# A change to a kernel

A Trainium2 kernel in Tile for eight cores. Each change is traced through the code before it is run; then its result is given, and at the end why.

## The inputs

From the reference program:

~~~python
D_MODEL = 2048
BATCH = 1
SEQ = 512
DEPTH = 1
MEM_LEN = 256
ROPE_THETA = 500000.0
EPS = 1e-6
Q_BLOCK = 128
NEG = -1e30
NSA_HEADS = 16
NSA_KV_HEADS = 4
NSA_HPG = NSA_HEADS // NSA_KV_HEADS
NSA_DK = 96
NSA_DV = 64
NSA_ROT = NSA_DK // 4
CMP_BLOCK = 32
CMP_STRIDE = 16
SEL_BLOCK = 64
SEL_TOPK = 16
WINDOW = 512
MLA_HEADS = 16
MLA_NOPE = 64
MLA_ROPE = 32
MLA_DV = 64
MLA_Q_RANK = 512
MLA_KV_RANK = 256
XA_HEADS = 4
XA_DIM = 128
D_FF = 4 * D_MODEL
SPLITS = (NSA_HEADS * NSA_DK,
          NSA_KV_HEADS * NSA_DK, NSA_KV_HEADS * NSA_DV,
          NSA_KV_HEADS * NSA_DK, NSA_KV_HEADS * NSA_DV,
          NSA_KV_HEADS * NSA_DK, NSA_KV_HEADS * NSA_DV,
          NSA_HEADS * 3,
          MLA_Q_RANK, MLA_KV_RANK, MLA_ROPE,
          D_MODEL, D_MODEL)
D_IN = (NSA_HEADS * NSA_DK + 3 * NSA_KV_HEADS * (NSA_DK + NSA_DV) + NSA_HEADS * 3
        + MLA_Q_RANK + MLA_KV_RANK + MLA_ROPE + 2 * D_MODEL)
kernel_name = 'hybrid_nsa_mla_gated_block'
~~~

The reference program's inputs, by name, type and shape, before any split over the cores:

~~~text
x: bfloat16 [1, 512, 2048]
mem: bfloat16 [1, 256, 2048]
g_mix: bfloat16 [1, 2048]
w_in: bfloat16 [1, 2048, 8400]
cmp_pos_k: bfloat16 [1, 32, 96]
cmp_w1_k: bfloat16 [1, 3072, 96]
cmp_w2_k: bfloat16 [1, 96, 96]
cmp_pos_v: bfloat16 [1, 32, 64]
cmp_w1_v: bfloat16 [1, 2048, 64]
cmp_w2_v: bfloat16 [1, 64, 64]
mla_g_q: bfloat16 [1, 512]
mla_w_uq: bfloat16 [1, 512, 1536]
mla_g_kv: bfloat16 [1, 256]
mla_w_uk: bfloat16 [1, 256, 1024]
mla_w_uv: bfloat16 [1, 256, 1024]
w_o_nsa: bfloat16 [1, 1024, 2048]
w_o_mla: bfloat16 [1, 1024, 2048]
w_out: bfloat16 [1, 2048, 2048]
g_xattn: bfloat16 [1, 2048]
g_mem: bfloat16 [1, 2048]
xa_wq: bfloat16 [1, 2048, 512]
xa_wkv: bfloat16 [1, 2048, 1024]
xa_wo: bfloat16 [1, 512, 2048]
g_mlp: bfloat16 [1, 2048]
w_ff1: bfloat16 [1, 2048, 8192]
w_ff2: bfloat16 [1, 8192, 2048]
g_final: bfloat16 [2048]
~~~

## The kernel

This version passes the check below. Parts that the changes do not touch are left out, as marked.

~~~python
import numpy as np
import ml_dtypes
import concourse.bass as bass
from concourse import mybir
BF = mybir.dt.bfloat16
HF = mybir.dt.float16
F32 = mybir.dt.float32
AF = mybir.ActivationFunctionType
ALU = mybir.AluOpType
AX = mybir.AxisListType
C8 = ("core_a", "core_b", "hbm")
EPS = 1e-6
NEG = -1e30
D = 2048
def input_shard_spec():
    return {
# ... lines 17 to 19 left out
        "xa_wq": (None, C8, None),
        "xa_wo": (None, None, C8),
# ... lines 22 to 25 left out
        "w_ff2": (None, C8, None),
# ... lines 27 to 29 left out
def _tables():
    p = np.arange(128)
    bf = []
    ident = np.eye(128, dtype=np.float32)
# ... lines 34 to 36 left out
    for tt in range(4):
# ... lines 38 to 46 left out
    bf = np.concatenate([ident, mask, cmask.reshape(128, 124), w, sel8, ones], 1)
    def rope(dim):
# ... lines 49 to 51 left out
        cc = np.concatenate([c, c], 1).reshape(4, 128, dim).transpose(1, 0, 2)
        ss = np.concatenate([-s, s], 1).reshape(4, 128, dim).transpose(1, 0, 2)
        return cc.reshape(128, -1), ss.reshape(128, -1)
# ... lines 55 to 60 left out
def kernel(tc, ins, outs):
    nc = tc.nc
    V, S, T, SY = nc.vector, nc.scalar, nc.tensor, nc.sync
    out = outs[0]
    pid = nc.partition_id()
    grp = pid // 2
    bft, ft = _tables()
    bfd = nc.inline_tensor(bft, name="ctab_bf")
    fd = nc.inline_tensor(ft, name="ctab_f")
    from contextlib import ExitStack
# ... lines 71 to 86 stand in the diff
            n = 1
            for d in shape:
                n *= d
            e = 2 if dt == F32 else 1
            v = t[0:p, off // 2:off // 2 + n * e]
            if dt != HF:
                v = v.bitcast(dt)
            if len(shape) > 1:
                names = [f"a{i}" for i in range(len(shape))]
                v = v.rearrange("p (" + " ".join(names) + ") -> p " + " ".join(names), **dict(zip(names, shape)))
            return v
        o_all = [P_.tile([128, 8, 2, 256], HF, name=f"oall{h}") for h in range(2)]
        mx_all = [P_.tile([128, 8, 2, 256], HF, name=f"mxall{h}") for h in range(2)]
        h2_all = [P_.tile([128, 8, 516], BF, name=f"h2all{h}") for h in range(2)]
        rs_rcv = [P_.tile([128, 2, 256], BF, name=f"rsrcv{h}") for h in range(2)]
        of = [t[:].rearrange("p a b c -> p (a b c)") for t in o_all]
        mf = [t[:].rearrange("p a b c -> p (a b c)") for t in mx_all]
        hf = [t[:].rearrange("p a b -> p (a b)") for t in h2_all]
        kv_all = [f[:, 0:3840].bitcast(HF).rearrange("p (t r c) -> p t r c", t=2, r=8) for f in hf]
        cg_all = [f[:, 0:3392].bitcast(F32).rearrange("p (t r c) -> p t r c", t=2, r=8) for f in mf]
        q_rcv = [f[:, 0:2064].bitcast(F32).rearrange("p (r c) -> p r c", r=8) for f in of]
        ox_all = [f[:, 2064:3088].rearrange("p (r c) -> p r c", r=8) for f in of]
        oxs = [f[:, 3604:3732] for f in of]
# ... lines 110 to 120 stand in the diff
        xh = sub(R1, 0, [16, 512])
        wg = sub(R1, 16 * KB, [16, 512], BF)
        memT = sub(R1, 0, [16, 256])
# ... lines 124 to 132 stand in the diff
            for d in shape:
                n *= d
# ... lines 135 to 144 stand in the diff
        u = r2([768], F32)
# ... lines 146 to 152 stand in the diff
        mask = cb[:, 128:256]
        cmask = cb[:, 256:380].rearrange("p (t n) -> p t n", t=4)
        wsel = cb[:, 380:620]
        sel8 = cb[0:8, 620:748]
        ones1 = cb[:, 748:749]
# ... lines 158 to 160 left out
        sbt = cf[:, 320:448].rearrange("p (t c) -> p t c", t=4)
        valid = cf[:, 448:449]
        gsum = cf[:, 449:577]
        identh = P_.tile([128, 128], HF, name="identh")
        sg = P_.tile([128, 4, 512], HF, name="sg")
# ... lines 166 to 181 stand in the diff
        gfin = P_.tile([8, 256], BF, name="gfin")
        r2s = P_.tile([128, 4], F32, name="r2s")
        gT = P_.tile([128, 48], F32, name="gT")
        rp = P_.tile([128, 4], F32, name="rp")
        E1s = ExitStack()
        E1 = E1s.enter_context(tc.sbuf_pool(name="early", bufs=1))
        E2 = E1s.enter_context(tc.sbuf_pool(name="early2", bufs=2))
        x = ins["x"][0]
# ... lines 190 to 195 stand in the diff
        w_uk = E1.tile([128, 2, 128], BF, name="w_uk")
        w_uv = E1.tile([128, 2, 128], BF, name="w_uv")
        w2k = E1.tile([96, 96], BF, name="w2k")
        w2v = E1.tile([64, 64], BF, name="w2v")
        pk = E1.tile([32, 96], BF, name="pk")
        pv = E1.tile([32, 64], BF, name="pv")
        xo = E1.tile([128, 4, 256], BF, name="xo")
        ld = SY.dma_start
        def load_x(tt):
            ld(out=xt[tt], in_=x[tt * 128:(tt + 1) * 128, :])
# ... lines 206 to 208 left out
        ld(out=cb[:], in_=bfd[:])
        ld(out=g42[0:16, :], in_=rows(ins["g_mix"][0]))
        load_x(1)
        ld(out=a1a[:, :, 0:240], in_=wcols(pid * 240 + 1536, 240))
        ld(out=a1a[:, :, 240:346], in_=wcols(pid * 106 + 3456, 106))
        load_x(2)
        load_x(3)
        ld(out=g42[16:32, :], in_=rows(ins["g_mem"][0]))
        ld(out=g42[32:34, :], in_=rows(ins["g_xattn"][0]))
        ld(out=g42[34:36, :], in_=rows(ins["g_mlp"][0]))
        ld(out=a1q, in_=wcols(pid * 192, 192))
        ld(out=cf[:], in_=fd[:])
        ld(out=gB[:, 0:512], in_=ins["mla_g_q"][:, :].to_broadcast([128, 512]))
        ld(out=gB[:, 512:768], in_=ins["mla_g_kv"][:, :].to_broadcast([128, 256]))
        ld(out=w_uq[:], in_=ins["mla_w_uq"][0].rearrange("(k p) c -> p k c", p=128))
        ld(out=w_uk[:], in_=ins["mla_w_uk"][0].rearrange("(k p) c -> p k c", p=128))
        ld(out=w_uv[:], in_=ins["mla_w_uv"][0].rearrange("(k p) c -> p k c", p=128))
        ld(out=pk[:], in_=ins["cmp_pos_k"][0])
        ld(out=pv[:], in_=ins["cmp_pos_v"][0])
        ld(out=w2k[:], in_=ins["cmp_w2_k"][0])
        ld(out=w2v[:], in_=ins["cmp_w2_v"][0])
# ... lines 230 to 241 stand in the diff
            cc.wait_inc(s, 16, acquire=[acq])
        V.tensor_copy(identh[:], ident)
        onesf = E1.tile([128, 128], F32, name="onesf")
        V.memset(onesf[:], 1.0)
        rb = E1.tile([128, 512], F32, name="rb")
        tp = tps(BF)
        T.transpose(tp[:, 0:16], g42[0:16, :], ident[0:16, 0:16])
        V.tensor_copy(gT[:, 0:16], tp[:, 0:16])
# ... lines 250 to 263 left out
        def rms_rows(t, n, junk):
            ss = SM.tile([128, 1], F32, tag="ss", name="ss")
            S.activation(junk, t.bitcast(BF), AF.Square, accum_out=ss[:])
            r = SM.tile([128, 1], F32, tag="rs", name="rs")
            V.tensor_scalar(r[:], ss[:], n * EPS, None, ALU.add)
            rsqrt(r[:], 1)
            return r
# ... lines 271 to 278 stand in the diff
                V.tensor_tensor(dst[:, b * 8:b * 8 + nv, col0:col0 + 128], tv[:, 0:nv, :],
                                gT[:, gcol + b * 8:gcol + b * 8 + nv].unsqueeze(2).to_broadcast([128, nv, 128]), ALU.mult)
                for k in range(nv, 8):
                    S.activation(dst[:, b * 8 + k, col0:col0 + 128], tv[:, k, :], AF.Identity,
                                 scale=gT[:, gcol + b * 8 + k:gcol + b * 8 + k + 1])
        def rope(x3, c3, s3, half, shape):
            ta = E2.tile(shape, F32, tag="ropea", name="ropea")
            tb = E2.tile(shape, F32, tag="ropeb", name="ropeb")
            V.tensor_tensor(ta[:], x3, c3, ALU.mult)
            V.tensor_tensor(tb[:, :, :, 0:half], x3[:, :, :, half:2 * half], s3[:, :, :, 0:half], ALU.mult)
            V.tensor_tensor(tb[:, :, :, half:2 * half], x3[:, :, :, 0:half], s3[:, :, :, half:2 * half], ALU.mult)
# ... lines 290 to 296 stand in the diff
            p2 = SM.tile([128, 1], F32, tag="p2", name="p2")
            V.tensor_scalar(p2[:].bitcast(I32), r[:].bitcast(I32), 23, 23, ALU.arith_shift_right, ALU.arith_shift_left)
            V.tensor_scalar(xt[tt], xt[tt], p2[:], None, ALU.mult)
            ip = SM.tile([128, 1], F32, tag="ip2", name="ip2")
            V.tensor_scalar(ip[:].bitcast(I32), p2[:].bitcast(I32), -1.0, float(0x7F000000), ALU.mult, ALU.add)
            V.tensor_scalar(rp[:, tt:tt + 1], r[:], ip[:], None, ALU.mult)
        def x_stage(h):
# ... lines 304 to 306 left out
            for b in range(4):
                tp = tps(BF)
                tv = tp[:].rearrange("p (k t c) -> p k t c", k=4, t=2)
                for t in range(2):
                    for k in range(4):
                        T.transpose(tv[:, k, t, :], xt[2 * h + t][:, (b * 4 + k) * 128:(b * 4 + k + 1) * 128], ident)
                for k in range(4):
                    kk_ = b * 4 + k
                    gk = gT[:, kk_:kk_ + 1]
                    S.activation(xh[:, kk_, hs], tp[:, k * 256:(k + 1) * 256], AF.Identity, scale=gk)
                    V.scalar_tensor_tensor(xl[:, kk_, hs], tp[:, k * 256:(k + 1) * 256], gk, xh[:, kk_, hs], ALU.mult, ALU.subtract)
# ... lines 318 to 324 stand in the diff
                S.activation(cgs[h][:, t, :], ps[:, 240:346], AF.Identity, scale=rp[:, tt:tt + 1])
                V.tensor_scalar(kvs[h][:, t, :], ps[:, 0:240], rp[:, tt:tt + 1], None, ALU.mult)
            send(cg_all[h], cgs[h], cg_all[h], repeat="R p t c -> S p t R c")
# ... lines 328 to 337 stand in the diff
                V.tensor_scalar(qn[:, t], ps[:, 0:192].rearrange("p (h c) -> p h c", h=2), rp[:, tt:tt + 1], SC, ALU.mult, ALU.mult)
# ... lines 339 to 347 stand in the diff
                    T.transpose(tv[:, hh, t, :], qn16[:, t, hh, :], identh[:])
            S.copy(qT[:, :, h * 256:(h + 1) * 256], tp[0:96, 0:512].rearrange("p (h c) -> p h c", h=2))
        kT = E1.tile([96, 2, 512], HF, name="kT")
        vv = E1.tile([128, 4, 3, 64], HF, name="vv")
        vm = E1.tile([128, 4, 128], HF, name="vm")
        kp = E1.tile([96, 2, 512], HF, name="kp")
        vp = E1.tile([64, 2, 512], HF, name="vp")
        gsg = E1.tile([128, 4, 2, 3], F32, name="gsg")
        posT = E1.tile([96, 64], F32, name="posT")
        kccT = E1.tile([96, 31], HF, name="kccT")
        vcc = [E1.tile([16, 64], HF, name=f"vcc{h}") for h in range(2)]
        def mla_prep(h):
# ... lines 360 to 362 left out
            for t in range(2):
                junk = u.bitcast(BF)
                S.activation(junk[:, 0:512], cv[:, t, 48:560], AF.Square, accum_out=ssq[:, 0, t:t + 1])
                S.activation(junk[:, 512:768], cv[:, t, 560:816], AF.Square, accum_out=ssq[:, 1, t:t + 1])
# ... lines 367 to 369 left out
            S.activation(gsg[:, 2 * h:2 * h + 2, :, :].rearrange("p t h c -> p t (h c)"), cv[:, :, bass.ds(pid * 6, 6)], AF.Tanh, scale=0.5)
# ... lines 371 to 374 left out
            V.tensor_tensor(krn[:, 1, :, 64:96], krf[:, :, 0, :], krn[:, 0, :, 64:96], ALU.subtract)
            for t in range(2):
                tt = 2 * h + t
                V.scalar_tensor_tensor(u[:, 0:512], cv[:, t, 48:560], rq[:, 0, t:t + 1], gB[:, 0:512], ALU.mult, ALU.mult)
                V.scalar_tensor_tensor(u[:, 512:768], cv[:, t, 560:816], rq[:, 1, t:t + 1], gB[:, 512:768], ALU.mult, ALU.mult)
# ... lines 380 to 386 stand in the diff
                    T.transpose(tp[0:96, 768:896], krn[:, e, t, :], identh[:])
                    (V.tensor_copy if e else S.copy)(cT[e][:, :, t * 128:(t + 1) * 128], tv)
                    V.tensor_copy(kmT[e][64:96, :, tt * 128:(tt + 1) * 128], tp[64:96, 768:896].unsqueeze(1).to_broadcast([32, 2, 128]))
            hs = slice(h * 256, (h + 1) * 256)
            ps = acc()
# ... lines 392 to 396 left out
            S.copy(kmT[0][0:64, :, hs], pv2)
            V.tensor_tensor(kmT[1][0:64, :, hs], pv2, kmT[0][0:64, :, hs], ALU.subtract)
            for t in range(2):
                tt = 2 * h + t
                ps = acc()
# ... lines 402 to 405 left out
                ps = acc()
                for k in range(2):
                    T.matmul(ps[:, 0:128], cT[0][:, 4 + k, t * 128:(t + 1) * 128], w_uv[:, k, :], start=(k == 0), stop=(k == 1))
                S.copy(vm[:, tt, :], ps[:, 0:128])
            rope(qmf[:, :, :, 64:96], cbt[:, 2 * h:2 * h + 2, :].unsqueeze(2).to_broadcast([128, 2, 2, 32]),
# ... lines 411 to 417 stand in the diff
                    for hh in range(2):
                        T.transpose(tv[:, e, hh, t, :], qmn[:, e, t, hh, :], identh[:])
            S.copy(qmT[0][:, :, hs], tp[0:96, 0:512].rearrange("p (h c) -> p h c", h=2))
            V.tensor_copy(qmT[1][:, :, hs], tp[0:96, 512:1024].rearrange("p (h c) -> p h c", h=2))
        def nsa_prep(h):
            kvv = kv_all[h].rearrange("p t r c -> p t (r c)")
            kk = E2.tile([128, 2, 3, 96], HF, tag="kk", name="kk")
            for t in range(2):
                src = kvv[:, t, :].rearrange("p (k c) -> p k c", k=3)
                V.tensor_copy(kk[:, t, :, :], src[:, :, bass.ds(grp * 96, 96)])
                V.tensor_copy(vv[:, 2 * h + t, :, :], src[:, :, bass.ds(grp * 64 + 384, 64)])
# ... lines 429 to 435 stand in the diff
                    T.transpose(tv[:, kd, t, :], kk[:, t, kd, :], identh[:])
            for t in range(2):
                T.transpose(tp[0:64, 768 + t * 128:896 + t * 128], vv[:, 2 * h + t, 0, :], identh[:])
            S.copy(kT[:, :, hs], tp[0:96, 256:768].rearrange("p (k c) -> p k c", k=2))
            for i in range(2):
                V.tensor_tensor(kp[:, i, hs].rearrange("p (n j) -> p n j", j=16), tp[0:96, 0:256].rearrange("p (n j) -> p n j", j=16),
                                posT[:, i * 16:(i + 1) * 16].unsqueeze(1).to_broadcast([96, 16, 16]), ALU.add)
                V.tensor_tensor(vp[:, i, hs].rearrange("p (n j) -> p n j", j=16), tp[0:64, 768:1024].rearrange("p (n j) -> p n j", j=16),
                                posT[0:64, 32 + i * 16:32 + (i + 1) * 16].unsqueeze(1).to_broadcast([64, 16, 16]), ALU.add)
# ... lines 445 to 447 left out
        def attn(tt, hh, kind):
            nk = tt + 1
            qs_ = slice(tt * 128, (tt + 1) * 128)
            if kind == 2:
                terms = [(qmT[0][:, hh, qs_], kmT[0][:, hh, :]), (qmT[1][:, hh, qs_], kmT[0][:, hh, :]), (qmT[0][:, hh, qs_], kmT[1][:, hh, :])]
            else:
                terms = [(qT[:, hh, qs_], kT[:, kind, :])]
            s = psS.tile([128, 512], F32, tag="s", name="s")
# ... lines 456 to 458 left out
            T.matmul(s[:, tt * 128:nk * 128], ident, mask, start=False, stop=True)
            nm = SM.tile([128, 1], F32, tag="nm", name="nm")
            V.tensor_reduce(nm[:], s[:, 0:nk * 128], AX.X, ALU.max, negate=True)
            p = E2.tile([128, 512], HF, tag="p", name="p")
            j = kind + 1 if kind < 2 else 3
            S.activation(p[:, 0:nk * 128], s[:, 0:nk * 128], AF.Exp, bias=nm[:], accum_out=sums[tt][:, j, hh:hh + 1])
            tp = tps()
            for k in range(nk):
                T.transpose(tp[:, k * 128:(k + 1) * 128], p[:, k * 128:(k + 1) * 128], identh[:])
            pt = E2.tile([128, 512], HF, tag="pt", name="pt")
            ptc[0] += 1
            (V.tensor_copy if ptc[0] % 2 else S.copy)(pt[:, 0:nk * 128], tp[:, 0:nk * 128])
# ... lines 471 to 474 left out
        def compress(h):
            n0, nb = (0, 15) if h == 0 else (15, 16)
            for (pt, w1, n, outp) in ((kp, w1k, 96, "k"), (vp, w1v, 64, "v")):
                ps = acc()
# ... lines 479 to 484 left out
                g = E2.tile([96, 16], HF, tag="gg", name="gg")
# ... lines 486 to 490 left out
                S.activation(u_, u_, AF.Tanh, scale=0.7978845608028654)
                V.scalar_tensor_tensor(g_, u_, 1.0, xs_, ALU.add, ALU.mult)
                ps2 = acc()
# ... lines 494 to 499 left out
        def cmp_attn(tt, hh):
            nb = 15 if tt < 2 else 31
            s = psS.tile([128, 512], F32, tag="s", name="s")
            T.matmul(s[:, 0:nb], qT[:, hh, tt * 128:(tt + 1) * 128], kccT[:, 0:nb], start=True, stop=False)
            T.matmul(s[:, 0:nb], ident, cmask[:, tt, 0:nb], start=False, stop=True)
            nm = SM.tile([128, 1], F32, tag="nm", name="nm")
            V.tensor_reduce(nm[:], s[:, 0:nb], AX.X, ALU.max, negate=True)
            p = E2.tile([128, 32], HF, tag="pc", name="pc")
            S.activation(p[:, 0:nb], s[:, 0:nb], AF.Exp, bias=nm[:], accum_out=sums[tt][:, 0, hh:hh + 1])
            tp = tps()
            T.transpose(tp[0:15, 0:128], p[:, 0:15], identh[:])
            pt = E2.tile([16, 256], HF, tag="ptc", name="ptc")
# ... lines 512 to 519 left out
        def start_tt(tt):
            sums[tt] = P_.tile([128, 4, 2], F32, name=f"sums{tt}")
            ops_[tt] = psO.tile([128, 4, 2, 64], F32, tag="o", name="o")
        def combine(tt):
            rs = SM.tile([128, 4, 2], F32, tag="rsum", name="rsum")
            V.reciprocal(rs[:], sums[tt][:])
            for hh in range(2):
                g = gsg[:, tt, hh, :]
                gt = SM.tile([128, 3], F32, tag="gt", name="gt")
                V.tensor_scalar(gt[:], g, 0.5, 0.5, ALU.mult, ALU.add)
# ... lines 530 to 536 stand in the diff
            V.tensor_tensor(on[:, 0, :], tmp[:, 0, :], tmp[:, 2, :], ALU.add)
            V.tensor_copy(on[:, 1, :], tmp[:, 3, :])
            tp = tps()
            for i in range(2):
                T.transpose(tp[:, i * 128:(i + 1) * 128], on[:, i, :], identh[:])
            h, t = tt // 2, tt % 2
            S.copy(oT[h][:, :, t * 128:(t + 1) * 128], tp[:, 0:256].rearrange("p (i c) -> p i c", i=2))
        def attention(tt):
            start_tt(tt)
            for kind in (2, 0, 1):
                for hh in range(2):
                    attn(tt, hh, kind)
            for hh in range(2):
                cmp_attn(tt, hh)
# ... lines 551 to 560 stand in the diff
            for m in range(2):
                ld(out=memt[m].bitcast(BF), in_=ins["mem"][0, m * 128:(m + 1) * 128, :])
            wkvd = ins["xa_wkv"][0]
            ld(out=wkv[:, :, 0:128], in_=wkvd[:, bass.ds(grp * 128, 128)].rearrange("(k p) c -> p k c", p=128))
            ld(out=wkv[:, :, 128:256], in_=wkvd[:, bass.ds(grp * 128 + 512, 128)].rearrange("(k p) c -> p k c", p=128))
            mfl = memT.rearrange("p k c -> p (k c)")
# ... lines 567 to 578 stand in the diff
            for i in range(4):
                ld(out=wf1[:, i * 4:(i + 1) * 4, :], in_=ins["w_ff1"][0][i * 512:(i + 1) * 512, :].rearrange("(k p) c -> p k c", p=128))
        def proj(h):
            hs = slice(h * 256, (h + 1) * 256)
            for m in range(2):
                ps = acc()
# ... lines 585 to 591 stand in the diff
                V.tensor_tensor(mxs[h][:, m, :], t1, t2, ALU.add)
            send(mx_all[h][:], mxs[h], mx_all[h][:], repeat="R p i c -> S p R i c")
        HH = W2
        def partial_ss(src, dstps):
            sq = HH.tile([128, 2, 256], BF, tag="sqb", name="sq")
            S.activation(sq[:], src, AF.Square)
# ... lines 598 to 605 left out
        def outq(h):
            hs = slice(h * 256, (h + 1) * 256)
            ps = acc()
            for m in range(2):
# ... lines 610 to 617 stand in the diff
            V.tensor_tensor(hg[:, 1], hgf[:], hg[:, 0], ALU.subtract)
            pss = acc()
            partial_ss(hT[:, :, hs], pss)
            V.tensor_copy(qs[h][:, :, 128].rearrange("p (d q) -> p d q", q=2), pss[:, 0:2].unsqueeze(1).to_broadcast([128, 4, 2]))
            for i in range(2):
                ps = acc()
                for j in range(2):
                    hd = 2 * i + j
                    for m in range(2):
                        for e in range(2):
                            T.matmul(ps[:, j * 256:(j + 1) * 256], w_xq[:, m, hd * 128:(hd + 1) * 128], hg[:, e, m, :], start=(m + e == 0), stop=(m + e == 2))
                (V.tensor_copy if i else S.copy)(qs[h][:, 4 * i:4 * i + 4, 0:128], ps[:].rearrange("p (s c) -> p s c", s=4))
            send(q_rcv[h], qs[h], q_rcv[h], rearrange="R p S c -> S p R c")
        def xattn(h):
            qf = SM.tile([128, 129], F32, tag="qf", name="qf")
            V.tensor_reduce(qf[:], q_rcv[h].rearrange("p r c -> p c r"), AX.X, ALU.add)
            ss = qf[:, 128:129]
            qx = SM.tile([128, 2, 128], BF, tag="qx", name="qx")
# ... lines 636 to 642 stand in the diff
            V.tensor_scalar(rx[:], ss, 1.0 / D, EPS, ALU.mult, ALU.add)
            rsqrt(rx[:], 1)
            nm = SM.tile([128, 1], F32, tag="nm", name="nm")
            V.tensor_reduce(nm[:], s[:, 0:256], AX.X, ALU.max, negate=True)
            V.tensor_tensor(nm[:], nm[:], rx[:], ALU.mult)
            p = W2.tile([128, 256], HF, tag="sqb", name="px")
            sm = SM.tile([128, 1], F32, tag="smx", name="smx")
# ... lines 650 to 661 stand in the diff
            send(ox_all[h], oxs[h], ox_all[h], repeat="R p c -> S p R c")
        def xout(h):
            hs = slice(h * 256, (h + 1) * 256)
            ps = acc()
            for m in range(2):
                for k in range(4):
                    T.matmul(ps[:, m * 256:(m + 1) * 256], w_xo[:, k, m * 128:(m + 1) * 128],
                             ox_all[h][:, 2 * k:2 * k + 2, :].rearrange("p q c -> p (q c)"), start=(k == 0), stop=(k == 3))
            V.tensor_tensor(hT[:, :, hs], ps[:].rearrange("p (m c) -> p m c", m=2), hT[:, :, hs], ALU.add)
            for m in range(2):
                V.tensor_scalar(h2s[h][:, m * 256:(m + 1) * 256], hT[:, m, hs], gT[:, 34 + m:35 + m], None, ALU.mult)
            pss = acc()
            partial_ss(hT[:, :, hs], pss)
            V.tensor_copy(h2s[h][:, 512:516].rearrange("p (t o) -> p t o", t=2), split_hl(pss))
# ... lines 676 to 682 stand in the diff
            S.copy(rss[:], tp[:, 0:512].rearrange("p (t c) -> p t c", t=2))
            send(rs_rcv[h][:], rss[:], rs_rcv[h][:], rearrange="R (S a) t c -> S (R a) t c", sizes={"a": 16})
        with nc.named_scope("x_stage0"):
            x_stage(0)
        with nc.named_scope("a1_stage0"):
            a1_stage(0)
        with nc.named_scope("x_stage1"):
# ... lines 690 to 722 stand in the diff
            attention(0)
        with nc.named_scope("attention1"):
            attention(1)
        send(o_all[0][:], oT[0][:], o_all[0][:], repeat="R p i c -> S p R i c")
        with nc.named_scope("nsa_prep1"):
            nsa_prep(1)
        with nc.named_scope("mla_prep1"):
# ... lines 730 to 742 stand in the diff
            memory()
        with nc.named_scope("outq0"):
            outq(0)
        with nc.named_scope("attention2"):
# ... lines 747 to 766 stand in the diff
            V.tensor_reduce(ssr[:], h2_all[h][:, :, 512:516].rearrange("p r (t o) -> p t r o", t=2), AX.XY, ALU.add)
# ... lines 768 to 774 stand in the diff
                S.activation(rl[:], ps[:, 0:256], AF.Relu)
                V.tensor_tensor(y[:, f, hs], rl[:], rl[:], ALU.mult)
# ... lines 777 to 792 stand in the diff
            xattn(1)
        with nc.named_scope("xout1"):
            xout(1)
        with nc.named_scope("ff10"):
# ... lines 797 to 807 left out
        for tt in range(4):
            h, t = tt // 2, tt % 2
            ps = acc()
            T.matmul(ps[:, 0:256], ident, rs_rcv[h][:, t, :], start=True, stop=False)
            for c in range(8):
                T.matmul(ps[:, 0:256], wsel[:, 112 - 16 * c:240 - 16 * c], ff_rcv[tt][:, c * 256:(c + 1) * 256], start=False, stop=(c == 7))
            junk = L.tile([128, 256], BF, tag="junkf", name="junkf")
            ss = SM.tile([128, 1], F32, tag="ssf", name="ssf")
            S.activation(junk[:], ps[:, 0:256], AF.Square, accum_out=ss[:])
            ps2 = acc()
            T.matmul(ps2[:, 0:1], gsum, ss[:], start=True, stop=True)
# ... lines 819 to 827 left out
~~~

## The check

Each version is built for the chip and then run in the instruction-level simulator with its race detector on. The run must end, and the outputs must be finite and agree with the reference within bounds. A version can fail by a data race, a semaphore race, a deadlock, NaN or inf, wrong values, a read of memory that it has not written, or a refusal by the build. The simulator fills memory that was never written with NaN and refuses most reads of bytes that still belong to an earlier tile. Tile gives a tile its slot at its first write; tiles of one tag take their slots in the order in which the code first writes them, while other ready work may be reordered; a deadlock over slots is found when the kernel is built.

## Change 1, to the kernel above

~~~diff
--- before.py
+++ after.py
@@ -71,16 +71,24 @@
     st = ExitStack()
     with st:
         P_ = st.enter_context(tc.sbuf_pool(name="persist", bufs=1))
+        W1 = st.enter_context(tc.sbuf_pool(name="work1", bufs=1))
         W2 = st.enter_context(tc.sbuf_pool(name="work2", bufs=2))
         SM = st.enter_context(tc.sbuf_pool(name="small", bufs=4))
         psA = st.enter_context(tc.psum_pool(name="psA", bufs=2))
         psS = st.enter_context(tc.psum_pool(name="psS", bufs=2))
         psT = st.enter_context(tc.psum_pool(name="psT", bufs=2))
-        psO = st.enter_context(tc.psum_pool(name="psO", bufs=2))
+        psO = st.enter_context(tc.psum_pool(name="psO", bufs=1))
+        psF = st.enter_context(tc.psum_pool(name="psF", bufs=1))
         I32 = mybir.dt.int32
         SC = 96.0 ** -0.5
         def acc():
             return psA.tile([128, 512], F32, tag="acc", name="acc")
+        def accS():
+            return psS.tile([128, 512], F32, tag="s", name="s")
+        def fil():
+            return psF.tile([128, 512], F32, tag="f", name="f")
+        def as16(t, dt=HF):
+            return t[:].bitcast(dt)
         def tps(dt=HF):
             return psT.tile([128, 1024], dt, tag="tp", name="tp")
         def sub(t, off, shape, dt=HF, p=128):
@@ -110,11 +118,15 @@
         qs = [hf[1][:, h * 2064:(h + 1) * 2064].bitcast(F32).rearrange("p (r c) -> p r c", r=8) for h in range(2)]
         ff_rcv = [of[t // 2][:, (t % 2) * 2048:(t % 2 + 1) * 2048].bitcast(BF) for t in range(4)]
         fin = [mf[t // 2][:, (t % 2) * 2048:(t % 2 + 1) * 2048].bitcast(BF).rearrange("p (r f) -> p r f", r=8) for t in range(4)]
+        KB = 1024
         R0 = P_.tile([128, 8192], HF, name="R0")
         R1 = P_.tile([128, 16384], HF, name="R1")
-        R2 = P_.tile([128, 17408], HF, name="R2")
-        KB = 1024
-        xt = [sub(R0, t * 4 * KB, [2048], BF) for t in range(4)]
+        R2 = P_.tile([128, 8192], HF, name="R2")
+        R3 = P_.tile([128, 8608], HF, name="R3")
+        hT = P_.tile([128, 2, 512], F32, name="hT")
+        hTf = hT[:].rearrange("p a b -> p (a b)").bitcast(BF)
+        xt = [hTf, of[0][:, 0:2048].bitcast(BF), of[1][:, 0:2048].bitcast(BF), of[1][:, 2048:4096].bitcast(BF)]
+        xl = sub(R0, 0, [16, 512])
         w_on = sub(R0, 0, [8, 256], BF)
         w_om = sub(R0, 4 * KB, [8, 256], BF)
         w_out = sub(R0, 8 * KB, [16, 256], BF)
@@ -124,9 +136,13 @@
         wkv = sub(R1, 8 * KB, [16, 256], BF)
         memt = [sub(R1, (16 + 4 * m) * KB, [2048]) for m in range(2)]
         wf1 = sub(R1, 0, [16, 1024], BF)
-        a1a = sub(R2, 0, [16, 346], BF)
-        a1q = sub(R2, 11072, [16, 192], BF)
-        xl = sub(R2, 17216, [16, 512])
+        a1a = sub(R3, 0, [16, 346], BF)
+        a1q = sub(R3, 11072, [16, 192], BF)
+        w1k = sub(R3, 0, [32, 96], BF, 96)
+        w1v = sub(R3, 6 * KB, [32, 64], BF, 64)
+        w_xq = sub(R3, 10 * KB, [2, 512], BF)
+        w_xo = sub(R3, 12 * KB, [4, 256], BF)
+        xT = sub(R3, 14 * KB, [2, 512], BF)
         o = [0]
         def r2(shape, dt=HF, p=128):
             n = (4 if dt == F32 else 2)
@@ -135,10 +151,6 @@
             off = o[0]
             o[0] += (n + 31) // 32 * 32
             return sub(R2, off, shape, dt, p)
-        w1k = r2([32, 96], BF, 96)
-        w1v = r2([32, 64], BF, 64)
-        qmT = [r2([2, 512], HF, 96) for e in range(2)]
-        kmT = [r2([2, 512], HF, 96) for e in range(2)]
         cT = [r2([6, 256]) for e in range(2)]
         krf = r2([2, 1, 32], F32)
         krn = r2([2, 2, 96])
@@ -146,7 +158,7 @@
         cn = r2([2, 768])
         qmf = r2([2, 2, 96], F32)
         qmn = r2([2, 2, 2, 96])
-        wf2 = sub(R2, 0, [8, 2048], BF)
+        wf2a = sub(R2, 0, [4, 2048], BF)
         cb = P_.tile([128, bft.shape[1]], BF, name="cb")
         cf = P_.tile([128, ft.shape[1]], F32, name="cf")
         ident = cb[:, 0:128]
@@ -166,16 +178,14 @@
         sgt = sg[:].rearrange("p a b -> p (a b)")
         kvs = [sub(sgt, h * 960, [2, 240]) for h in range(2)]
         cgs = [sub(sgt, 1920 + h * 848, [2, 106], F32) for h in range(2)]
-        hT = P_.tile([128, 2, 512], F32, name="hT")
-        xjunk = hT[:].rearrange("p a b -> p (a b)").bitcast(BF)
+        qk = P_.tile([128, 4096], HF, name="qk")
+        qmT = [sub(qk, e * 2 * KB, [2, 512], HF, 96) for e in range(2)]
+        kmT = [sub(qk, (4 + e * 2) * KB, [2, 512], HF, 96) for e in range(2)]
         mxs_ = [P_.tile([128, 516], HF, name=f"mxs{h}") for h in range(2)]
         mxs = [t[:, 0:512].rearrange("p (a b) -> p a b", a=2) for t in mxs_]
         h2s = [t[:].bitcast(BF) for t in mxs_]
         oT = [P_.tile([128, 2, 256], HF, name=f"oT{h}") for h in range(2)]
         rss = P_.tile([128, 2, 256], BF, name="rss")
-        w_xq = P_.tile([128, 2, 512], BF, name="w_xq")
-        w_xo = P_.tile([128, 4, 256], BF, name="w_xo")
-        xT = P_.tile([128, 2, 512], BF, name="xT")
         kx = P_.tile([128, 256], HF, name="kx")
         vx = P_.tile([128, 2, 128], HF, name="vx")
         gF = P_.tile([128, 256], F32, name="gF")
@@ -190,6 +200,9 @@
         win = ins["w_in"][0]
         def wcols(off, n):
             return win[:, bass.ds(off, n)].rearrange("(k p) c -> p k c", p=128)
+        all_recv = [t[:] for t in o_all + mx_all + h2_all + rs_rcv]
+        cc = st.enter_context(tc.collective(replica_groups=[list(range(8))], shared_outs=all_recv, sems=30))
+        sems = list(cc.sems)
         g42 = E1.tile([48, 128], BF, name="g42")
         gB = E1.tile([128, 768], BF, name="gB")
         w_uq = E1.tile([128, 4, 192], BF, name="w_uq")
@@ -230,12 +243,7 @@
         ld(out=wg[:, :, 0:256], in_=wcols(pid * 256 + 4304, 256))
         ld(out=wg[:, :, 256:512], in_=wcols(pid * 256 + 6352, 256))
         ld(out=xo[:], in_=x[:, bass.ds(pid * 256, 256)].rearrange("(t p) c -> p t c", p=128))
-        ld(out=w_xq[:], in_=ins["xa_wq"][0].rearrange("(k p) c -> p k c", p=128))
-        ld(out=w_xo[:], in_=ins["xa_wo"][0].rearrange("(k p) c -> p k c", p=128))
         ld(out=gfin[:], in_=ins["g_final"].rearrange("(c f) -> c f", c=8))
-        all_recv = [t[:] for t in o_all + mx_all + h2_all + rs_rcv]
-        cc = st.enter_context(tc.collective(replica_groups=[list(range(8))], shared_outs=all_recv, sems=30))
-        sems = list(cc.sems)
         def send(dst, src, acq, **kw):
             s = sems.pop(0)
             cc.remote_dma_broadcast_einops(dst, src, remote_sem=s, **kw)
@@ -271,8 +279,8 @@
         def norm_T(xtile, r, dst, gcol, col0):
             V.tensor_scalar(xtile, xtile.bitcast(BF), r[:], float(D) ** 0.5, ALU.mult, ALU.mult)
             for b in range(2):
-                tp = tps()
-                tv = tp[:].rearrange("p (k c) -> p k c", k=8)
+                tp = as16(fil())
+                tv = tp.rearrange("p (k c) -> p k c", k=8)
                 for k in range(8):
                     T.transpose(tv[:, k, :], xtile[:, (b * 8 + k) * 128:(b * 8 + k + 1) * 128], identh[:])
                 nv = 8 if b == 0 else 4
@@ -290,7 +298,7 @@
             V.tensor_tensor(x3, ta[:], tb[:], ALU.add)
         def x_rows(tt):
             ss = SM.tile([128, 1], F32, tag="ss", name="ss")
-            S.activation(xjunk, xt[tt], AF.Square, accum_out=ss[:])
+            S.activation(of[0][:, 2048:4096].bitcast(BF), xt[tt], AF.Square, accum_out=ss[:])
             r = SM.tile([128, 1], F32, tag="rs", name="rs")
             V.tensor_scalar(r[:], ss[:], 1.0 / D, EPS, ALU.mult, ALU.add)
             rsqrt(r[:], 1)
@@ -318,7 +326,7 @@
         def a1_stage(h):
             for t in range(2):
                 tt = 2 * h + t
-                ps = acc()
+                ps = accS()
                 for e, xx in enumerate((xh, xl)):
                     for k in range(16):
                         T.matmul(ps[:, 0:346], xx[:, k, tt * 128:(tt + 1) * 128], a1a[:, k, :], start=(k + e == 0), stop=(k + e == 16))
@@ -328,10 +336,10 @@
             send(kv_all[h], kvs[h], kv_all[h], repeat="R p t c -> S p t R c")
         qT = E1.tile([96, 2, 512], HF, name="qT")
         def q_stage(h):
-            qn = W2.tile([128, 2, 2, 96], F32, tag="hg", name="qn")
+            qn = W1.tile([128, 2, 2, 96], F32, tag="hg", name="qn")
             for t in range(2):
                 tt = 2 * h + t
-                ps = acc()
+                ps = fil()
                 for e, xx in enumerate((xh, xl)):
                     for k in range(16):
                         T.matmul(ps[:, 0:192], xx[:, k, tt * 128:(tt + 1) * 128], a1q[:, k, :], start=(k + e == 0), stop=(k + e == 16))
@@ -339,9 +347,9 @@
             rope(qn[:, :, :, 0:24],
                  ca[:, 2 * h:2 * h + 2, :].unsqueeze(2).to_broadcast([128, 2, 2, 24]),
                  sa[:, 2 * h:2 * h + 2, :].unsqueeze(2).to_broadcast([128, 2, 2, 24]), 12, [128, 2, 2, 24])
-            tp = tps()
+            tp = as16(fil())
             tv = tp[0:96, 0:512].rearrange("p (h t c) -> p h t c", h=2, t=2)
-            qn16 = W2.tile([128, 2, 2, 96], HF, tag="sqb", name="qn16")
+            qn16 = W1.tile([128, 2, 2, 96], HF, tag="qn16", name="qn16")
             S.copy(qn16[:], qn[:])
             for t in range(2):
                 for hh in range(2):
@@ -380,7 +388,7 @@
                 S.copy(cn[:, 0, :], u[:])
                 V.tensor_tensor(cn[:, 1, :], u[:], cn[:, 0, :], ALU.subtract)
                 for e in range(2):
-                    tp = tps()
+                    tp = as16(acc())
                     tv = tp[:, 0:768].rearrange("p (k c) -> p k c", k=6)
                     for k in range(6):
                         T.transpose(tv[:, k, :], cn[:, e, k * 128:(k + 1) * 128], identh[:])
@@ -411,7 +419,7 @@
                  sbt[:, 2 * h:2 * h + 2, :].unsqueeze(2).to_broadcast([128, 2, 2, 32]), 16, [128, 2, 2, 32])
             S.copy(qmn[:, 0], qmf[:])
             V.tensor_tensor(qmn[:, 1], qmf[:], qmn[:, 0], ALU.subtract)
-            tp = tps()
+            tp = as16(acc())
             tv = tp[0:96, :].rearrange("p (e h t c) -> p e h t c", e=2, h=2, t=2)
             for e in range(2):
                 for t in range(2):
@@ -429,7 +437,7 @@
             rope(kk[:, :, :, 0:24], ca[:, 2 * h:2 * h + 2, :].unsqueeze(2).to_broadcast([128, 2, 3, 24]),
                  sa[:, 2 * h:2 * h + 2, :].unsqueeze(2).to_broadcast([128, 2, 3, 24]), 12, [128, 2, 3, 24])
             hs = slice(h * 256, (h + 1) * 256)
-            tp = tps()
+            tp = as16(acc())
             tv = tp[0:96, 0:768].rearrange("p (k t c) -> p k t c", k=3, t=2)
             for kd in (1, 2, 0):
                 for t in range(2):
@@ -530,7 +538,7 @@
                 V.tensor_tensor(rs[:, 0:3, hh], rs[:, 0:3, hh], gt[:], ALU.mult)
             if tt == 0:
                 V.tensor_scalar(rs[:, 0, :], rs[:, 0, :], valid, None, ALU.mult)
-            tmp = W2.tile([128, 4, 128], F32, tag="t1", name="otmp")
+            tmp = W1.tile([128, 4, 128], F32, tag="otmp", name="otmp")
             V.tensor_tensor(tmp[:].rearrange("p k (h c) -> p k h c", h=2), ops_[tt][:], rs[:].unsqueeze(3).to_broadcast([128, 4, 2, 64]), ALU.mult)
             on = E2.tile([128, 2, 128], HF, tag="on", name="on")
             V.tensor_tensor(tmp[:, 0, :], tmp[:, 0, :], tmp[:, 1, :], ALU.add)
@@ -551,10 +559,10 @@
             combine(tt)
         def gates():
             for m in range(4):
-                ps = acc()
+                ps = fil()
                 for k in range(16):
                     T.matmul(ps[:], wg[:, k, m * 128:(m + 1) * 128], xh[:, k, :], start=(k == 0), stop=(k == 15))
-                gz = W2.tile([128, 512], F32, tag="t1", name="gz")
+                gz = W1.tile([128, 512], F32, tag="gz", name="gz")
                 V.tensor_tensor(gz[:], ps[:], rb[:], ALU.mult)
                 S.activation(sg[:, m, :], gz[:], AF.Tanh, scale=0.5)
         def memory():
@@ -567,12 +575,12 @@
             rm = [rms_rows(memt[m], D, mfl[:, m * 2048:(m + 1) * 2048]) for m in range(2)]
             for m in range(2):
                 norm_T(memt[m], rm[m], memT, 16, m * 128)
-            ps = acc()
+            ps = fil()
             for k in range(16):
                 T.matmul(ps[:, 0:256], wkv[:, k, 0:128], memT[:, k, :], start=(k == 0), stop=(k == 15))
             V.tensor_copy(kx[:], ps[:, 0:256])
             for m in range(2):
-                ps = acc()
+                ps = fil()
                 for k in range(16):
                     T.matmul(ps[:, 0:128], memT[:, k, m * 128:(m + 1) * 128], wkv[:, k, 128:256], start=(k == 0), stop=(k == 15))
                 V.tensor_copy(vx[:, m, :], ps[:, 0:128])
@@ -585,7 +593,7 @@
                 for ab, w in ((0, w_on), (1, w_om)):
                     for r in range(8):
                         T.matmul(ps[:, ab * 256:(ab + 1) * 256], w[:, r, m * 128:(m + 1) * 128], o_all[h][:, r, ab, :], start=(r == 0), stop=(r == 7))
-                tt_ = W2.tile([128, 512], F32, tag="t1", name="t1")
+                tt_ = W1.tile([128, 512], F32, tag="t1", name="t1")
                 t1, t2 = tt_[:, 0:256], tt_[:, 256:512]
                 V.scalar_tensor_tensor(t1, sg[:, m, hs], 1.0, ps[:, 0:256], ALU.add, ALU.mult)
                 V.scalar_tensor_tensor(t2, sg[:, 2 + m, hs], 1.0, ps[:, 256:512], ALU.add, ALU.mult)
@@ -610,8 +618,8 @@
                 for k in range(16):
                     T.matmul(ps[:, m * 256:(m + 1) * 256], w_out[:, k, m * 128:(m + 1) * 128], mx_all[h][:, k // 2, k % 2, :], start=(k == 0), stop=(k == 15))
             V.scalar_tensor_tensor(hT[:, :, hs], ps[:].rearrange("p (m c) -> p m c", m=2), 0.5, xT[:, :, hs], ALU.mult, ALU.add)
-            hgf = W2.tile([128, 2, 256], F32, tag="t1", name="hgf")
-            hg = W2.tile([128, 2, 2, 256], BF, tag="hg", name="hg")
+            hgf = W1.tile([128, 2, 256], F32, tag="t1", name="hgf")
+            hg = W1.tile([128, 2, 2, 256], BF, tag="hg", name="hg")
             for m in range(2):
                 V.tensor_scalar(hgf[:, m, :], hT[:, m, hs], gT[:, 32 + m:33 + m], None, ALU.mult)
             S.copy(hg[:, 0], hgf[:])
@@ -636,7 +644,7 @@
             V.tensor_scalar(qf[:, 0:128], qf[:, 0:128], 128.0 ** -0.5, None, ALU.mult)
             V.tensor_copy(qx[:, 0, :], qf[:, 0:128])
             V.tensor_tensor(qx[:, 1, :], qf[:, 0:128], qx[:, 0, :], ALU.subtract)
-            s = psS.tile([128, 512], F32, tag="s", name="s")
+            s = fil()
             for e in range(2):
                 T.matmul(s[:, 0:256], qx[:, e, :], kx[:], start=(e == 0), stop=(e == 1))
             rx = SM.tile([128, 1], F32, tag="rx", name="rx")
@@ -650,12 +658,12 @@
             S.activation(p[:], s[:, 0:256], AF.Exp, bias=nm[:], scale=rx[:], accum_out=sm[:])
             V.reciprocal(sm[:], sm[:])
             V.tensor_scalar(p[:], p[:], sm[:], None, ALU.mult)
-            tp = tps()
+            tp = as16(fil())
             for m in range(2):
                 T.transpose(tp[:, m * 128:(m + 1) * 128], p[:, m * 128:(m + 1) * 128], identh[:])
             pt = W2.tile([128, 256], HF, tag="sqb", name="ptx")
             V.tensor_copy(pt[:], tp[:, 0:256])
-            ps = acc()
+            ps = fil()
             for m in range(2):
                 T.matmul(ps[:, 0:128], vx[:, m, :], pt[:, m * 128:(m + 1) * 128], start=(m == 0), stop=(m == 1))
             S.copy(oxs[h], ps[:, 0:128])
@@ -676,7 +684,7 @@
             send(h2_all[h][:], h2s[h], h2_all[h][:], repeat="R p c -> S p R c")
             hb = W2.tile([128, 2, 256], BF, tag="sqb", name="hb")
             S.copy(hb[:], hT[:, :, hs])
-            tp = tps(BF)
+            tp = as16(acc(), BF)
             for t in range(2):
                 for m in range(2):
                     T.transpose(tp[:, t * 256 + m * 128:t * 256 + (m + 1) * 128], hb[:, m, t * 128:(t + 1) * 128], ident)
@@ -690,33 +698,28 @@
             x_stage(1)
         with nc.named_scope("a1_stage1"):
             a1_stage(1)
-        for tt in range(4):
-            dg = W2.tile([128, 128], F32, tag="t1", name="diag")
-            V.tensor_scalar(dg[:], ident, rp[:, tt:tt + 1], None, ALU.mult)
-            ps = acc()
-            T.matmul(ps[:, 0:128], onesf[:], dg[:], start=True, stop=True)
-            S.copy(rb[:, tt * 128:(tt + 1) * 128], ps[:, 0:128])
+        tp = as16(fil(), BF)
+        T.transpose(tp[0:96, 0:32], pk[:], ident[0:32, 0:32])
+        T.transpose(tp[0:64, 32:64], pv[:], ident[0:32, 0:32])
+        T.transpose(tp[:, 64:100], g42[0:36, :], ident[0:36, 0:36])
+        V.tensor_copy(posT[:, 0:32], tp[0:96, 0:32])
+        V.tensor_copy(posT[0:64, 32:64], tp[0:64, 32:64])
+        V.tensor_copy(gT[:, 16:36], tp[:, 80:100])
+        with nc.named_scope("nsa_prep0"):
+            nsa_prep(0)
+        with nc.named_scope("mla_prep0"):
+            mla_prep(0)
         with nc.named_scope("q_stage0"):
             q_stage(0)
         with nc.named_scope("q_stage1"):
             q_stage(1)
-        tp = tps(BF)
-        T.transpose(tp[0:96, 0:32], pk[:], ident[0:32, 0:32])
-        T.transpose(tp[0:64, 32:64], pv[:], ident[0:32, 0:32])
-        V.tensor_copy(posT[:, 0:32], tp[0:96, 0:32])
-        V.tensor_copy(posT[0:64, 32:64], tp[0:64, 32:64])
-        tp = tps(BF)
-        T.transpose(tp[:, 0:36], g42[0:36, :], ident[0:36, 0:36])
-        V.tensor_copy(gT[:, 16:36], tp[:, 16:36])
         ld(out=w1k, in_=ins["cmp_w1_k"][0].rearrange("(j d) c -> d j c", d=96))
         ld(out=w1v, in_=ins["cmp_w1_v"][0].rearrange("(j d) c -> d j c", d=64))
         ld(out=w_on, in_=ins["w_o_nsa"][0].rearrange("(k p) c -> p k c", p=128))
         ld(out=w_om, in_=ins["w_o_mla"][0].rearrange("(k p) c -> p k c", p=128))
         ld(out=w_out, in_=ins["w_out"][0].rearrange("(k p) c -> p k c", p=128))
-        with nc.named_scope("nsa_prep0"):
-            nsa_prep(0)
-        with nc.named_scope("mla_prep0"):
-            mla_prep(0)
+        ld(out=w_xq, in_=ins["xa_wq"][0].rearrange("(k p) c -> p k c", p=128))
+        ld(out=w_xo, in_=ins["xa_wo"][0].rearrange("(k p) c -> p k c", p=128))
         with nc.named_scope("compress0"):
             compress(0)
         with nc.named_scope("attention0"):
@@ -730,13 +733,19 @@
             mla_prep(1)
         with nc.named_scope("compress1"):
             compress(1)
-        with nc.named_scope("gates"):
-            gates()
-        tp = tps(BF)
+        tp = as16(fil(), BF)
         for m in range(2):
             for t in range(4):
                 T.transpose(tp[:, m * 512 + t * 128:m * 512 + (t + 1) * 128], xo[:, t, m * 128:(m + 1) * 128], ident)
-        V.tensor_copy(xT[:], tp[:].rearrange("p (m c) -> p m c", m=2))
+        V.tensor_copy(xT, tp.rearrange("p (m c) -> p m c", m=2))
+        for tt in range(4):
+            dg = W1.tile([128, 128], F32, tag="gz", name="diag")
+            V.tensor_scalar(dg[:], ident, rp[:, tt:tt + 1], None, ALU.mult)
+            ps = fil()
+            T.matmul(ps[:, 0:128], onesf[:], dg[:], start=True, stop=True)
+            S.copy(rb[:, tt * 128:(tt + 1) * 128], ps[:, 0:128])
+        with nc.named_scope("gates"):
+            gates()
         with nc.named_scope("proj0"):
             proj(0)
         with nc.named_scope("memory"):
@@ -747,20 +756,26 @@
             attention(2)
         with nc.named_scope("xattn0"):
             xattn(0)
+        with nc.named_scope("xout0"):
+            xout(0)
         with nc.named_scope("attention3"):
             attention(3)
         send(o_all[1][:], oT[1][:], o_all[1][:], repeat="R p i c -> S p R i c")
-        for i in range(4):
-            ld(out=wf2[:, i * 2:(i + 1) * 2, :], in_=ins["w_ff2"][0][i * 256:(i + 1) * 256, :].rearrange("(k p) c -> p k c", p=128))
+        with nc.named_scope("proj1"):
+            proj(1)
         E1s.close()
         L = st.enter_context(tc.sbuf_pool(name="late", bufs=1))
         L2 = st.enter_context(tc.sbuf_pool(name="late2", bufs=2))
-        ps = acc()
+        wf2b = L.tile([128, 4, 2048], BF, name="wf2b")
+        w2d = ins["w_ff2"][0]
+        for i in range(2):
+            ld(out=wf2a[:, i * 2:(i + 1) * 2, :], in_=w2d[i * 256:(i + 1) * 256, :].rearrange("(k p) c -> p k c", p=128))
+        for i in range(2):
+            ld(out=wf2b[:, i * 2:(i + 1) * 2, :], in_=w2d[512 + i * 256:768 + i * 256, :].rearrange("(k p) c -> p k c", p=128))
+        ps = fil()
         T.matmul(ps[:, 0:256], sel8, gfin[:], start=True, stop=True)
         V.tensor_copy(gF[:], ps[:, 0:256])
-        with nc.named_scope("xout0"):
-            xout(0)
-        y = L.tile([128, 8, 512], BF, name="y")
+        y = sub(qk, 0, [8, 512], BF)
         def ff1(h):
             hs = slice(h * 256, (h + 1) * 256)
             ssr = SM.tile([128, 2], F32, tag="ssr", name="ssr")
@@ -768,7 +783,7 @@
             V.tensor_scalar(ssr[:], ssr[:], 1.0 / D, EPS, ALU.mult, ALU.add)
             V.reciprocal(r2s[:, 2 * h:2 * h + 2], ssr[:])
             for f in range(8):
-                ps = acc()
+                ps = accS()
                 for k in range(16):
                     T.matmul(ps[:, 0:256], wf1[:, k, f * 128:(f + 1) * 128], h2_all[h][:, k // 2, (k % 2) * 256:(k % 2 + 1) * 256], start=(k == 0), stop=(k == 15))
                 rl = L2.tile([128, 256], BF, tag="rl", name="rl")
@@ -777,16 +792,14 @@
         def ff2(tt):
             fs = L2.tile([128, D], BF, tag="fs", name="fs")
             for c in range(4):
-                ps = psS.tile([128, 512], F32, tag="s", name="s") if c % 2 else acc()
+                ps = tps()[:].bitcast(F32)
                 for f in range(8):
-                    T.matmul(ps[:], y[:, f, tt * 128:(tt + 1) * 128], wf2[:, f, c * 512:(c + 1) * 512], start=(f == 0), stop=(f == 7))
+                    T.matmul(ps, y[:, f, tt * 128:(tt + 1) * 128], (wf2a if f < 4 else wf2b)[:, f % 4, c * 512:(c + 1) * 512], start=(f == 0), stop=(f == 7))
                 if c % 2:
-                    V.tensor_scalar(fs[:, c * 512:(c + 1) * 512], ps[:], r2s[:, tt:tt + 1], None, ALU.mult)
+                    V.tensor_scalar(fs[:, c * 512:(c + 1) * 512], ps, r2s[:, tt:tt + 1], None, ALU.mult)
                 else:
-                    S.activation(fs[:, c * 512:(c + 1) * 512], ps[:], AF.Identity, scale=r2s[:, tt:tt + 1])
+                    S.activation(fs[:, c * 512:(c + 1) * 512], ps, AF.Identity, scale=r2s[:, tt:tt + 1])
             send(ff_rcv[tt], fs[:], ff_rcv[tt], rearrange="R (S a) c -> S (R a) c", sizes={"a": 16})
-        with nc.named_scope("proj1"):
-            proj(1)
         with nc.named_scope("outq1"):
             outq(1)
         with nc.named_scope("xattn1"):
~~~

### Trace

1. The hunks, in order.
- Pools: W1 (bufs=1) added; `psO` goes from 2 to 1; `psF` (1) added; helpers `accS`, `fil`, `as16`.
- Regions: R2 shrinks to 8192 elements, R3 is new (8608), `hT` moves up. `xt` now lies in `hT`, `of[0]` and `of[1]`; `xl` in R0; `a1a`, `a1q`, `w1k`, `w1v`, `w_xq`, `w_xo`, `xT` in R3; `qmT`, `kmT` in new `qk`; `wf2a` in R2.
- `tc.collective` is created before the loads.
- `norm_T`, `q_stage`, `gates`, `memory`, `xattn` use `fil()`; `a1_stage` and `ff1` use `accS()`; `mla_prep`, `nsa_prep` and `xout` transposes use `as16(acc())`; `ff2` uses `tps()`.
- W2 tags `t1`, `hg` become W1 tags `t1`, `hg`, `otmp`, `gz`, `qn16`.
- Order: both preps before `q_stage`; diag after `compress1`; `xout0` before `attention3`; `proj1` before `E1s.close()`; `wf2b` in L, `y` in `qk`.

2. PSUM space. psA 2, psS 2, psT 2, psO 1, psF 1 give 8 banks. Each tile is 2 KiB: [128,512] F32, [128,1024] HF, [128,4,2,64] F32. The Trainium skill's PSUM page gives 8 banks of 2 KiB, so it fits exactly.

3. Overlay sizes. R2 allots `cT` 2×3072, `krf` 256, `krn` 768, `u` 3072, `cn` 3072, `qmf` 1536, `qmn` 1536: 16384 bytes, equal to 8192×2. `wf2a` is 4×2048×2 = 16384. R3: `a1a` 16×346×2 = 11072, `a1q` 6144, end 17216 = 8608×2. Later in R3: `w1k` 0–6144, `w1v` to 10240, `w_xq` to 12288, `w_xo` to 14336, `xT` to 16384. `qk`: four views of 2048 fill 8192, and `y` is 8×512×2 = 8192. `xl` is 16384 in R0. All fit.

4. Lifetimes in R0 and R3. Does `ld(out=w_on, ...)` overwrite `xl` too early? The last `xl` read is in `q_stage(1)`, traced before that load. `a1a` is last read in `a1_stage(1)` and `a1q` in `q_stage(1)`, both before `ld(out=w1k` and `ld(out=w_xq`. `xT` is written after `compress1` and first read in `outq(0)`. Closed by program order plus Tile's WAR tracking on the underlying tile.

5. R2 and `qk`. The preps moved before `q_stage` write R2 and `qk`, neither of which holds `xl` or `a1q` any more. `wf2a` loads after `mla_prep(1)`, R2's last reader. `y` is written in `ff1`, after `attention(3)`, the last reader of `qmT`/`kmT`. `ff2` takes f<4 from `wf2a` (rows 0–511) and f≥4 from `wf2b` (rows 512–1023, `f % 4`). Indices agree.

6. `xt` in receive buffers. Could a peer's `o_all[0]` broadcast land in `xt[1]` while this core still transposes it? `xt[1]` is `of[0][:, 0:2048]` and the junk is the other half; `xt[2]`, `xt[3]` are the halves of `of[1]`. All are read only in `x_stage`. The peer sends after `attention(1)`, which needs `kv_all` from this core. `kv_all[1]` is not needed by `attention(1)`, so `xt[2]` and `xt[3]` rest on the later `o_all[1]` send, which follows `nsa_prep(1)`. That one waits for this core's `a1_stage(1)` data, itself behind `x_stage(1)`. For `of[0]`, `xt[1]` feeds `xh`/`xl` of `a1_stage(0)`, whose data the peer needed. The junk half is still written by `x_rows(2)` and `x_rows(3)` in stage 1, possibly later than a fast peer's `attention(1)`.

7. That leaves the junk half on the send's own protocol. The same kernel already re-receives over locally used memory: `ff_rcv` overwrites `oxs` written by `S.copy(oxs[h], ...)`, and `h2_all[1]` overwrites `qs`, with no manual wait. Those need the peers to know that local accesses of `dst` are over. `tc.collective` now precedes every `load_x`, so the local accesses are traced under it as `oxs` was. That likeness suggests safety; the collective's body is not printed.

8. `hT` as `xt[0]`: 2×512×4 = 4096 bytes = 2048 BF. Last read is in `x_stage(0)`; `outq(0)` writes it later. Closed.

9. `psF` with one slot. Does any user hold one tile while needing another? `q_stage`: `ps` ends at `V.tensor_scalar(qn[:, t], ...)`, then `tp`. `xattn`: `s` ends at the Exp, `tp` at `V.tensor_copy(pt[:], tp[:, 0:256])`, then `ps`. `norm_T` drains `tv` before the next `b`. Diag, gates, memory and gfin drain each tile. `kx` comes from an earlier tile than `xattn`'s `s`. No cycle.

10. Other single slots. `psO`: `combine(tt)` ends each `attention(tt)` before the next `start_tt`. W1 `t1`: `hgf` ends at the `hg[:, 1]` subtraction and `tt_` at the `mxs` add. `hg` and `qn` are used once per call; `gz` once per `m`. No nesting.

11. `acc` and the moved `xout(0)`. Its first acc matmul waits for remote `ox_all[0]`, and `proj(1)`'s acc follows. `xattn(0)` uses no acc, and `attention(3)` uses psS, psT and psO only. Every core runs the same order, so no cross-core wait points backward. The reordered `sems.pop(0)` also matches on all cores.

12. `as16` transposes: output bitcast to HF for HF inputs and BF for BF inputs, 128 or 32/36 columns, even counts, contiguous. The skill's rule that such a transpose writes whole 4-byte words is met. `gT[:, 16:36]` from `tp[:, 80:100]` is 64+16 to 64+36, right. `posT` is filled before `nsa_prep(0)` reads it. `ff2` puts F32 matmuls in a bitcast tps tile, started by `start=(f == 0)`.

13. New names. `xout(0)` now runs before `L` exists; its printed lines use `W2`, and `HH = W2`. The body of `split_hl` is left out. `rb` and `onesf` are written before E1 closes; `gates` is the last reader of `rb`.

14. SBUF in bytes per partition. Persist: receive buffers 51328; R0–R3 82752; `hT` 4096; `cb` 1504; `cf` 2336; `identh` 256; `sg` 4096; `qk` 8192; `mxs` 2112; `oT` 2048; `rss` 1024; `kx`, `vx` 1024; `gF` 1024; `gfin` 512; small ones 384: 162688. W1 8960, W2 2048, SM about 5632 printed: 179328. E1 21024 and E2 about 10944: 211296. The limit is about 208 KiB, leaving about 1.5 KB for tags in unprinted lines. Each small SM or E2 tag costs 128 bytes, so about 12 fit. The growth over the passing version is +832 persist and +768 work, 1600 in all.

15. Late phase: 179328 + `wf2b` 16384 + `fs` 8192 + `rl` 1024 + `junkf` 512 = 205440, leaving about 7.5 KB for the unprinted final tiles. Likely enough, though not closed.

16. Weighing. No fault is found on the printed lines. The riskiest access is the junk write to `of[0][:, 2048:4096]` against a peer's `o_all[0]` broadcast; the printed lines do not close it, and it is only likely safe, by likeness to the `oxs`/`ff_rcv` reuse. Next comes the SBUF total, tight but under by the sum. The forecast is a pass, with a space refusal the main alternative.

Verdict before the run: it passes the check (chance of passing: 75 in 100).

### Result

The version passed the check.

## Why change 1 passed

A near version read memory that it had not written, or went out of bounds:

~~~text
concourse.bass_interp.WorkerFailure: Worker process crashed during simulation: 1 (exit code 1), 2 (exit code 1), 3 (exit code 1), 4 (exit code 1), 5 (exit code 1), 7 (exit code 1), 8 (exit code 1)
Worker 1 raised RuntimeError: Attempt to read data for sbuf tensor posT_217 (id: 55) accessed memory that's uninitialized
(The other workers' errors are in this exception's `raised`, and on stderr.)
~~~

From that version to this one:

~~~diff
--- before.py
+++ after.py
@@ -699,4 +699,11 @@
         with nc.named_scope("a1_stage1"):
             a1_stage(1)
+        tp = as16(fil(), BF)
+        T.transpose(tp[0:96, 0:32], pk[:], ident[0:32, 0:32])
+        T.transpose(tp[0:64, 32:64], pv[:], ident[0:32, 0:32])
+        T.transpose(tp[:, 64:100], g42[0:36, :], ident[0:36, 0:36])
+        V.tensor_copy(posT[:, 0:32], tp[0:96, 0:32])
+        V.tensor_copy(posT[0:64, 32:64], tp[0:64, 32:64])
+        V.tensor_copy(gT[:, 16:36], tp[:, 80:100])
         with nc.named_scope("nsa_prep0"):
             nsa_prep(0)
@@ -707,11 +714,4 @@
         with nc.named_scope("q_stage1"):
             q_stage(1)
-        tp = as16(fil(), BF)
-        T.transpose(tp[0:96, 0:32], pk[:], ident[0:32, 0:32])
-        T.transpose(tp[0:64, 32:64], pv[:], ident[0:32, 0:32])
-        T.transpose(tp[:, 64:100], g42[0:36, :], ident[0:36, 0:36])
-        V.tensor_copy(posT[:, 0:32], tp[0:96, 0:32])
-        V.tensor_copy(posT[0:64, 32:64], tp[0:64, 32:64])
-        V.tensor_copy(gT[:, 16:36], tp[:, 80:100])
         ld(out=w1k, in_=ins["cmp_w1_k"][0].rearrange("(j d) c -> d j c", d=96))
         ld(out=w1v, in_=ins["cmp_w1_v"][0].rearrange("(j d) c -> d j c", d=64))
~~~

The reordering brings `nsa_prep(0)` ahead of `q_stage`, and that could most easily have broken `posT`. The printed lines of `nsa_prep` add `posT[:, i * 16:(i + 1) * 16]` into `kp` and `posT[0:64, 32 + i * 16:32 + (i + 1) * 16]` into `vp`. The only printed writes of `posT` are `V.tensor_copy(posT[:, 0:32], tp[0:96, 0:32])` and `V.tensor_copy(posT[0:64, 32:64], tp[0:64, 32:64])`. This version puts them, with their transposes of `pk` and `pv`, before `nsa_prep(0)`, so the reads depend on earlier writes and wait for them.

In the near version the same block stood after `q_stage(1)`, thus after `nsa_prep(0)`. Its run reports a read of `posT_217` that is "uninitialized". The message names the tensor, not the reading instruction; the `kp` or `vp` add in `nsa_prep` is the likely one. The diff from that version moves only this seven-line block.

The deciding rule is in the message and the check: memory never written must as a rule not be read. Tile's dependency tracking follows the order in which the code traces accesses, so a later-traced write cannot feed an earlier-traced read.

The block also fills `gT[:, 16:36]` from `tp[:, 80:100]`; its printed uses come later, in `memory` and after.

The trace in hindsight. The forecast was right. Step 12 decided it: "`posT` is filled before `nsa_prep(0)` reads it".

Step 14 is false in "Each small SM or E2 tag costs 128 bytes": a 32-byte tag takes 4 × 32 = 128 in SM (`bufs=4`) but 2 × 32 = 64 in E2 (`bufs=2`). Its sum of 211296 recounts. Step 1 is loose in deriving the W1 tag `qn16` from `t1` and `hg`: before the change `qn16` was a W2 tile of tag `sqb`.

Steps 7 and 16 rest on a guess about the unprinted collective, and step 6 on the left-out opening of `x_stage`. The pass shows that neither the build's space check nor the race detector objected, so it settles the tight total and the junk write to `of[0][:, 2048:4096]` as far as the simulator sees; it settles nothing about the chip.

To carry over. When a stage is moved earlier in a Tile kernel, list each tile it reads and check that the writes which fill the bytes it reads stand ahead of it too.
